# A change to a kernel

A Trainium2 kernel in Tile for eight cores. Each change is traced through the code before it is run; then its result is given, and at the end why.

## The inputs

From the reference program:

~~~python
D_MODEL = 1024
BATCH = 1
SEQ = 512
DEPTH = 1
PLE_DIM = 256
D_MIX = D_MODEL
CONV_WIDTH = D_MIX // 2
CONV_HEADS = 8
POOL_WIDTH = D_MIX - CONV_WIDTH
POOL_WINDOWS = (2, 4, 8, 16)
POOL_GROUP = POOL_WIDTH // len(POOL_WINDOWS)
IN_PROJ_WIDTH = 3 * CONV_WIDTH + POOL_WIDTH
CONV_K = 3
PEER_HEADS = 8
PEER_QDIM = 256
PEER_HALF = PEER_QDIM // 2
N_KEYS = 128
N_EXPERTS = N_KEYS * N_KEYS
PEER_TOPK = 16
TOKEN_BLOCK = 128
EPS = 1e-6
kernel_name = "hybrid_conv_pool_peer_block"
_drawn_inputs = setup_float32
def setup_float32(seed: int = 0) -> dict:
    key = jax.random.key(0)
    ks = jax.random.split(key, 20)
    f32 = jnp.float32
    def nrm(k, shape, scale):
        return jax.random.normal(k, shape, f32) * scale
    def gain(k, shape):
        return 1.0 + 0.05 * jax.random.normal(k, shape, f32)
    return {
        "x": nrm(ks[0], (BATCH, SEQ, D_MODEL), 1.0),
        "p": nrm(ks[1], (DEPTH, BATCH, SEQ, PLE_DIM), 1.0),
        "g_mix": gain(ks[2], (DEPTH, D_MODEL)),
        "w_in": nrm(ks[3], (DEPTH, D_MODEL, IN_PROJ_WIDTH), D_MODEL ** -0.5),
        "conv_w": nrm(ks[4], (DEPTH, CONV_K, CONV_WIDTH), CONV_K ** -0.5),
        "pool_w": nrm(ks[5], (DEPTH, len(POOL_WINDOWS), POOL_GROUP, POOL_GROUP), POOL_GROUP ** -0.5),
        "pool_scale": gain(ks[6], (DEPTH, POOL_WIDTH)),
        "w_o": nrm(ks[7], (DEPTH, D_MIX, D_MODEL), D_MIX ** -0.5),
        "g_ffn": gain(ks[8], (DEPTH, D_MODEL)),
        "w_q": nrm(ks[9], (DEPTH, D_MODEL, PEER_HEADS * PEER_QDIM), D_MODEL ** -0.5),
        "sub_keys": nrm(ks[10], (DEPTH, PEER_HEADS, 2, N_KEYS, PEER_HALF), PEER_HALF ** -0.5),
        "expert_u": nrm(ks[11], (DEPTH, N_EXPERTS, D_MODEL), D_MODEL ** -0.5),
        "expert_v": nrm(ks[12], (DEPTH, N_EXPERTS, D_MODEL), PEER_HEADS ** -0.5),
        "g_ple": gain(ks[13], (DEPTH, D_MODEL)),
        "w_ple_gate": nrm(ks[14], (DEPTH, D_MODEL, D_MODEL), D_MODEL ** -0.5),
        "w_ple_proj": nrm(ks[15], (DEPTH, PLE_DIM, D_MODEL), PLE_DIM ** -0.5),
        "g_final": gain(ks[16], (D_MODEL,)),
    }
def setup_float32(seed=0):
    import zlib
    import numpy as np
    out = dict(_drawn_inputs(seed))
    spreads = {}
    factors = {'g_ple': 7.703}
    for name, (base, spread) in spreads.items():
        noise = np.random.default_rng([zlib.crc32(name.encode()), seed]).standard_normal(out[name].shape)
        drawn = base * np.exp(spread * noise) if base else spread * noise
        out[name] = __import__('jax').numpy.asarray(drawn.astype(out[name].dtype))
    for name, factor in factors.items():
        out[name] = (out[name] * factor).astype(out[name].dtype)
    return out
def setup_inputs():
    return {k: jnp.asarray(v).astype(jnp.bfloat16) for k, v in setup_float32(0).items()}
~~~

## The kernel

This version passes the check below.

~~~python
import numpy as np
import ml_dtypes
import concourse.bass as bass
import concourse.tile as tile
from concourse import mybir
ALU = mybir.AluOpType
ACTF = mybir.ActivationFunctionType
BF = mybir.dt.bfloat16
F32 = mybir.dt.float32
I32 = mybir.dt.int32
G8 = [list(range(8))]
EPS = 1e-6
SEGS = ((0, 1, 16), (1, 1, 8), (2, 2, 5), (4, 4, 3), (8, 8, 1))
NU1 = 7
NXB = 16
NC_ = sum(na * nb for _, na, nb in SEGS)
def input_shard_spec():
    ax = ("core_a", "core_b", "hbm")
    return {
        "p": (None, None, ax, None),
        "conv_w": (None, None, ax),
        "w_q": (None, None, ax),
        "sub_keys": (None, ax, None, None, None),
    }
def _band():
    t = np.arange(512)
    out = np.zeros((8, 128, 5, 128), np.float32)
    for g in range(4):
        hw = 1 << g
        lo = np.clip(t - hw, 0, 512)
        hi = np.clip(t + hw, 0, 512)
        m = ((t[:, None] >= lo[None]) & (t[:, None] < hi[None])) / (hi - lo)[None] - np.eye(512)
        blk = lambda i, j: m[128 * i:128 * i + 128, 128 * j:128 * j + 128]
        tab = np.stack([blk(0, 0), blk(1, 1), blk(3, 3), blk(0, 1), blk(2, 1)], 1)
        out[2 * g:2 * g + 2] = tab[None]
    return out.astype(ml_dtypes.bfloat16).reshape(8, 128, 640)
def kernel(tc, ins, outs):
    nc = tc.nc
    out = outs[0]
    pid = nc.sync.partition_id()
    band_d = nc.inline_tensor(_band(), name="band_tab")
    ident_d = nc.inline_tensor(np.eye(128).astype(ml_dtypes.bfloat16), name="ident_tab")
    pair = (np.arange(128)[:, None] % 64 == np.arange(128)[None] % 64).astype(np.float32)
    pair_d = nc.inline_tensor(pair, name="pair_tab")
    quar = (np.arange(128)[:, None] % 32 == np.arange(128)[None] % 32).astype(np.float32)
    quar_d = nc.inline_tensor(quar, name="quar_tab")
    selT = np.zeros((128, 4, 64), np.float32)
    for c in range(4):
        for r in range(8):
            for q in range(16):
                selT[r * 16 + q, c, 16 * c + q] = 1
    sel_d = nc.inline_tensor(selT.astype(ml_dtypes.bfloat16).reshape(128, 256), name="sel_tab")
    from contextlib import ExitStack
    es = ExitStack()
    with es:
        per = es.enter_context(tc.sbuf_pool(name="per", bufs=1))
        psT = es.enter_context(tc.psum_pool(name="psT", bufs=1))
        psU = es.enter_context(tc.psum_pool(name="psU", bufs=1))
        xu = [psU.tile([128, 512], F32, name=f"xu{b}") for b in range(2)]
        psM = es.enter_context(tc.psum_pool(name="psM", bufs=2))
        psB = es.enter_context(tc.psum_pool(name="psB", bufs=3))
        def mm(shape=(128, 512)):
            return psM.tile(list(shape), F32, name="mm", tag="mm")
        def big(shape=(128, 512), dt=F32):
            return psB.tile(list(shape), dt, name="big", tag="big")
        def tr(shape):
            return psT.tile(list(shape), BF, name="tr", tag="tr")
        dma = nc.sync.dma_start
        ust = es.enter_context(tc.sbuf_pool(name="ust", bufs=7))
        early = tc.sbuf_pool(name="early", bufs=1)
        ea = early.__enter__()
        DEP = mybir.DependencyInfo(mybir.DependencyClass.Sync, mybir.DependencyReason.DATA)
        paced = []
        gate_dma = [None]
        def pdma(lag=4, eng=None, **kw):
            d = (eng or nc.sync).dma_start(**kw)
            if gate_dma[0] is not None:
                after(d, gate_dma[0])
            if len(paced) >= lag:
                tc.add_manual_dep(d.ins, paced[-lag].ins.name, DEP, reason="pacing")
            paced.append(d)
            return d
        def fill(n, prev=None):
            w = big()
            for _ in range(n):
                m = nc.tensor.matmul(w[:], lhsT=warm[:, 0:128], rhs=warm[:], start=True, stop=True)
                if prev is not None:
                    after(m, prev)
            return m
        def after(a, b):
            tc.add_manual_dep(a.ins, b.ins.name, DEP, reason="order")
        ident = per.tile([128, 128], BF, name="ident")
        dma(out=ident[:], in_=ident_d[:, :])
        eps_s = per.tile([128, 2], F32, name="eps_s")
        nc.vector.memset(eps_s[:, 0:1], EPS)
        nc.vector.memset(eps_s[:, 1:2], 4 * EPS)
        rs0 = per.tile([128, 1], F32, name="rs0")
        nc.scalar.activation(out=rs0[:], in_=eps_s[:, 0:1], func=ACTF.Sqrt)
        warm = per.tile([128, 512], BF, name="warm")
        nc.vector.memset(warm[:], 0.0)
        rows = ea.tile([16, 128], BF, name="rows")
        nc.vector.memset(rows[:], 0.0)
        dma(out=rows[0:8, :], in_=ins["g_mix"][0].rearrange("(k d) -> k d", d=128))
        dma(out=rows[8:12, :], in_=ins["pool_scale"][0].rearrange("(k d) -> k d", d=128))
        dma(out=rows[12:15, 0:64], in_=ins["conv_w"][0])
        x_sb = ea.tile([128, 4, 1024], BF, name="x_sb", tag="x8")
        xv = ins["x"][0].rearrange("(b p) d -> p b d", p=128)
        w_in = ea.tile([128, 8, 4, 64], BF, name="w_in")
        wiv = ins["w_in"][0].rearrange("(k d) (s c) -> d k s c", d=128, s=4)
        for j in range(4):
            (nc.scalar.dma_start if j % 2 == 0 else dma)(out=x_sb[:, j, :], in_=xv[:, j, :])
        for j, s in ((0, 1), (1, 0), (3, 3), (2, 2)):
            dma(out=w_in[:, :, j, :], in_=wiv[:, :, s, bass.ds(pid * 64, 64)])
        band = ea.tile([128, 5, 128], BF, name="band")
        pdma(out=band[:].rearrange("p a b -> p (a b)"), in_=band_d[bass.ds(pid, 1), :, :].rearrange("o p f -> (o p) f"))
        pwh = ea.tile([128, 8, 128], BF, name="pwh")
        pdma(out=pwh[64:128, :, :], in_=ins["pool_w"][0].rearrange("g (r c) d -> c (g r) d", c=64))
        x_own = ea.tile([128, 512], BF, name="x_own")
        for hf in range(2):
            pdma(out=x_own[64 * hf:64 * hf + 64, :], in_=ins["x"][0][bass.ds(pid * 64, 64), 512 * hf:512 * hf + 512])
        woc = ea.tile([128, 4, 1024], BF, name="woc")
        wocv = ins["w_o"][0][0:512].rearrange("(r g p) n -> g r p n", r=8, p=16)
        for g in range(4):
            pdma(out=woc[:, g, :], in_=wocv[g])
        wop = ea.tile([128, 4, 1024], BF, name="wop")
        wov = ins["w_o"][0][512:1024].rearrange("(g d) n -> d g n", d=128)
        for g in range(0, 4, 2):
            pdma(out=wop[:, g:g + 2, :], in_=wov[:, g:g + 2, :])
        pair_s = ea.tile([128, 128], F32, name="pair_s")
        rowb = lambda nm, src, lag=4: [pdma(lag=lag, out=nm[64 * hf:64 * hf + 64, :], in_=src[512 * hf:512 * hf + 512].unsqueeze(0).to_broadcast([64, 512])) for hf in range(2)]
        gf = ea.tile([128, 512], BF, name="gf")
        UT = per.tile([128, 16, 4, 128], F32, name="UT", tag="UT")
        uv = ins["expert_u"][0].rearrange("(c i j) d -> c j i d", c=8, j=128)
        us = []
        def load_u(i0, i1):
            for i in range(i0, i1):
                u = ust.tile([128, 1024], BF, name="u", tag="u")
                pdma(lag=99 if i < 7 else 3, out=u[:], in_=uv[bass.ds(pid, 1), :, i, :].rearrange("o p f -> (o p) f"))
                us.append(u)
        load_u(0, 1)
        iok_s = per.tile([128, 128], I32, name="iok_s")
        nc.gpsimd.iota(iok_s[:], pattern=[[1, 128]], base=0, channel_multiplier=0)
        iox_s = per.tile([128, 128, 16], BF, name="iox_s")
        nc.gpsimd.iota(iox_s[:], pattern=[[1, 128], [0, 16]], base=0, channel_multiplier=0, allow_small_or_imprecise_dtypes=True)
        identf = per.tile([128, 128], F32, name="identf")
        nc.gpsimd.tensor_copy(identf[:], ident[:])
        one_s = per.tile([128, 1], F32, name="one_s")
        nc.gpsimd.memset(one_s[:], 1.0)
        ones_f = ea.tile([128, 128], F32, name="ones_f")
        nc.gpsimd.memset(ones_f[:], 1.0)
        def rpow(dst, ssq, n, e=0):
            root = per.tile([128, n], F32, name="root", tag=f"root{n}")
            nc.scalar.activation(out=root[:], in_=ssq, func=ACTF.Sqrt, bias=eps_s[:, e:e + 1])
            nc.vector.reciprocal(dst, root[:])
        fill(7)
        cols_ps = tr((128, 16))
        nc.tensor.transpose(cols_ps[:], rows[:], ident[0:16, 0:16])
        cols = per.tile([128, 16], F32, name="cols")
        nc.vector.tensor_copy(cols[:], cols_ps[:])
        xT = ea.tile([128, 8, 512], BF, name="xT")
        ssq = per.tile([128, 4], F32, name="ssq")
        rstd = per.tile([128, 4], F32, name="rstd")
        row_ps = mm()
        for b in range(4):
            t = big((128, 8, 128), BF)
            for k in range(8):
                xm = nc.tensor.transpose(t[:, k, :], x_sb[:, b, 128 * k:128 * k + 128], ident[:])
            if b < 3:
                fill(3, xm)
            xTb = xT[:, :, 128 * b:128 * b + 128]
            nc.vector.tensor_copy(xTb[:, 0:4, :], t[:, 0:4, :])
            nc.vector.tensor_copy(xTb[:, 4:8, :], t[:, 4:8, :])
            sq = ea.tile([128, 1024], BF, name="sq", tag="sq")
            nc.scalar.activation(out=sq[:], in_=x_sb[:, b, :], func=ACTF.Square, scale=1.0 / 32, accum_out=ssq[:, b:b + 1])
        for b in (0, 1, 3, 2):
            wv = w_in[:, :, b, :]
            (nc.gpsimd if b % 2 else nc.vector).tensor_tensor(out=wv, in0=wv, in1=cols[:, 0:8].unsqueeze(2).to_broadcast([128, 8, 64]), op=ALU.mult)
        rpow(rstd[:], ssq[:], 4)
        cb_ps = mm()
        for k in range(8):
            cbm = nc.tensor.matmul(cb_ps[:], lhsT=w_in[:, k, 0:2, :].rearrange("p s c -> p (s c)"), rhs=xT[:, k, :], start=(k == 0), stop=(k == 7))
        fr = [cbm]
        def fchain(m):
            after(m, fr[0])
            fr[0] = m
        v_ps = big((128, 512))
        def v_mm(ks):
            for k in ks:
                fchain(nc.tensor.matmul(v_ps[:], lhsT=w_in[:, k, 2:4, :].rearrange("p s c -> p (s c)"), rhs=xT[:, k, :], start=(k == 0), stop=(k == 7)))
        v_mm(range(0, 4))
        for b in range(4):
            dgb = ea.tile([128, 128], F32, name="dgb", tag="dgb", bufs=4)
            nc.vector.tensor_scalar(out=dgb[:], in0=ones_f[:], scalar1=rstd[:, b:b + 1], scalar2=None, op0=ALU.mult)
            fchain(nc.tensor.transpose(row_ps[:, 128 * b:128 * b + 128], dgb[:], identf[:]))
        row = ea.tile([128, 512], F32, name="row")
        row2 = ea.tile([64, 512], F32, name="row2")
        nc.scalar.activation(out=row2[:], in_=row_ps[0:64, :], func=ACTF.Square)
        nc.scalar.activation(out=row[:], in_=row_ps[:], func=ACTF.Copy)
        v_mm(range(4, 8))
        uT = ea.tile([128, 512], BF, name="uT")
        nc.scalar.activation(out=uT[64:128, :], in_=v_ps[64:128, :], func=ACTF.Copy)
        c_sb = ea.tile([64, 512], F32, name="c_sb")
        nc.vector.tensor_tensor(out=c_sb[:], in0=row2[:], in1=cb_ps[0:64, :], op=ALU.mult)
        z = ea.tile([64, 514], BF, name="z")
        nc.gpsimd.memset(z[:, 0:1], 0.0)
        nc.gpsimd.memset(z[:, 513:514], 0.0)
        zm = nc.vector.tensor_tensor(out=z[:, 1:513], in0=c_sb[:], in1=v_ps[0:64, :], op=ALU.mult)
        fchain(fill(2))
        u_ps = tr((128, 4, 64))
        for b in range(4):
            fchain(nc.tensor.transpose(u_ps[:, b, :], uT[64:128, 128 * b:128 * b + 128], ident[64:128, 64:128]))
        u_sb = ea.tile([128, 4, 64], BF, name="u_sb")
        usm = nc.vector.tensor_tensor(out=u_sb[:], in0=u_ps[:], in1=rstd[:].unsqueeze(2).to_broadcast([128, 4, 64]), op=ALU.mult)
        after(usm, zm)
        b_sb = ea.tile([64, 512], F32, name="b_sb")
        after(nc.vector.tensor_tensor(out=b_sb[:], in0=row[64:128, :], in1=cb_ps[64:128, :], op=ALU.mult), usm)
        dg = ea.tile([64, 3, 64], BF, name="dg")
        for k in range(3):
            nc.gpsimd.tensor_scalar(out=dg[:, k, :], in0=ident[0:64, 0:64], scalar1=cols[0:64, 12 + k:13 + k], scalar2=None, op0=ALU.mult)
        pb0 = ea.tile([128, 4], F32, name="pb0")
        nc.gpsimd.partition_broadcast(pb0[:], identf[0:1, 0:4])
        yc_ps = mm()
        for k in range(3):
            fchain(nc.tensor.matmul(yc_ps[0:64, :], lhsT=dg[:, k, :], rhs=z[:, k:k + 512], start=(k == 0), stop=(k == 2)))
        yp_ps = big((128, 512))
        for b in range(4):
            steps = [(b, 0 if b == 0 else 2 if b == 3 else 1)]
            if b > 0:
                steps.append((b - 1, 3))
            if b < 3:
                steps.append((b + 1, 4))
            for n, (src, tb) in enumerate(steps):
                ym = nc.tensor.matmul(yp_ps[64:128, 128 * b:128 * b + 128], lhsT=u_sb[:, src, :], rhs=band[:, tb, :],
                                      start=(n == 0), stop=(n == len(steps) - 1))
                fchain(ym)
        yT = ea.tile([128, 512], BF, name="yT")
        nc.scalar.activation(out=yT[64:128, :], in_=yp_ps[64:128, :], func=ACTF.Copy)
        nc.vector.tensor_tensor(out=yT[0:64, :], in0=b_sb[:], in1=yc_ps[0:64, :], op=ALU.mult)
        gate_dma[0] = fill(1, ym)
        load_u(1, 3)
        rowb(gf, ins["g_ffn"][0], 99)
        pdma(lag=99, out=pair_s[:], in_=pair_d[:, :])
        load_u(3, 7)
        wq = ea.tile([128, 4, 2, 256], BF, name="wq")
        wqv = ins["w_q"][0].rearrange("(q p e) n -> p q e n", q=4, e=2)
        for q in range(4):
            pdma(lag=99, out=wq[:, q, :, :], in_=wqv[:, q, :, :])
        sk = per.tile([128, 2, 128], BF, name="sk")
        h_ps = mm()
        xom = nc.tensor.matmul(h_ps[:], lhsT=ident[:], rhs=x_own[:], start=True, stop=False, skip_group_check=True)
        after(xom, gate_dma[0])
        fr[0] = xom
        fchain(fill(3, xom))
        yTo = ea.tile([128, 8, 64], BF, name="yTo")
        yTc = ea.tile([128, 4, 64], BF, name="yTc")
        with tc.collective(replica_groups=G8, shared_outs=[yTo[64:128], yTc[:]], sems=2) as cc:
            inc = cc.remote_dma_broadcast_einops(yTc[:], yT[0:64, :], remote_sem=cc.sems[1], rearrange="R (g p) (S t) -> S (R p) g t", sizes={"p": 16})
            inc2 = cc.remote_dma_broadcast_einops(yTo[64:128], yT[64:128, :], remote_sem=cc.sems[0], rearrange="R p (S t) -> S p R t")
            cc.wait_inc(cc.sems[1], inc, acquire=[yTc[:]])
            cc.wait_inc(cc.sems[0], inc2, acquire=[yTo[64:128]])
        py_ps = big((128, 4, 64))
        def conv_mm(rs):
            for r in rs:
                for hf in range(2):
                    fchain(nc.tensor.matmul(h_ps[64 * hf:64 * hf + 64, :], lhsT=yTc[:, r, :], rhs=woc[:, r, 512 * hf:512 * hf + 512],
                                            start=False, stop=False, skip_group_check=True))
        conv_mm((0, 1))
        for g in range(4):
            for rr in range(2):
                fchain(nc.tensor.matmul(py_ps[:, g, :], lhsT=pwh[64:128, 2 * g + rr, :], rhs=yTo[64:128, 2 * g + rr, :], start=(rr == 0), stop=(rr == 1)))
        conv_mm((2, 3))
        yP = ea.tile([128, 4, 64], BF, name="yP")
        nc.vector.tensor_tensor(out=yP[:], in0=py_ps[:], in1=cols[:, 8:12].unsqueeze(2).to_broadcast([128, 4, 64]), op=ALU.mult)
        for g in range(4):
            for hf in range(2):
                hm = nc.tensor.matmul(h_ps[64 * hf:64 * hf + 64, :], lhsT=yP[:, g, :], rhs=wop[:, g, 512 * hf:512 * hf + 512],
                                 start=False, stop=(g == 3), skip_group_check=True)
        def row_rstd(src, nm, mat=pair_s, tie=lambda m: None, half=False, ps=None):
            s1 = per.tile([128, 1], F32, name="s1" + nm)
            sq = per.tile([128, 512], BF, name="sq2", tag="sq2")
            nc.scalar.activation(out=sq[:, 0:src.shape[-1]], in_=src, func=ACTF.Square, scale=(2.0 if half else 1.0) / 32, accum_out=s1[:])
            sp = ps() if ps else psT.tile([128, 1], F32, name="sp", tag="tr")
            m = nc.tensor.matmul(sp[:, 0:1], lhsT=mat[:], rhs=s1[:], start=True, stop=True)
            tie(m)
            r = per.tile([128, 1], F32, name="r" + nm)
            rpow(r[:], sp[:, 0:1], 1, 1 if half else 0)
            return r, m
        r2, spm = row_rstd(h_ps[:], "ffn")
        hg = per.tile([128, 512], F32, name="hg")
        nc.vector.tensor_tensor(out=hg[:], in0=gf[:], in1=h_ps[:], op=ALU.mult)
        h = per.tile([128, 512], F32, name="h")
        nc.scalar.activation(out=h[:], in_=h_ps[:], func=ACTF.Copy)
        hq = [per.tile([128, 256], F32, name=f"hq{g}") for g in range(2)]
        for g in range(2):
            for qd in range(4):
                dma(out=hq[g][32 * qd:32 * qd + 32, :], in_=h[64 * (qd // 2) + 32 * g:64 * (qd // 2) + 32 * g + 32, 256 * (qd % 2):256 * (qd % 2) + 256])
        xn2 = per.tile([128, 512], BF, name="xn2")
        nc.vector.tensor_scalar(out=xn2[:], in0=hg[:], scalar1=r2[:], scalar2=None, op0=ALU.mult)
        dma(out=sk[:], in_=ins["sub_keys"][0, 0].rearrange("p n c -> n p c"))
        XR = per.tile([128, 4, 1024], BF, name="XR", tag="Vb")
        for hf in range(2):
            dma(out=XR[0:128:32, :, 512 * hf:512 * hf + 512], in_=xn2[64 * hf + 48:64 * hf + 64, :])
        t = psT.tile([128, 2, 128], F32, name="trf", tag="tr")
        for c in range(2):
            xm = nc.tensor.transpose(t[:, c, :], xn2[:].bitcast(F32)[:, 128 * c:128 * c + 128], identf[:])
        xn2T = per.tile([128, 2, 2, 64], F32, name="xn2T")
        nc.vector.tensor_copy(xn2T[:].rearrange("p h c t -> p c h t"), t[:].rearrange("p c (h t) -> p c h t", h=2))
        X2 = [per.tile([128, 8, 128], BF, name=f"X2{n}") for n in range(4)]
        with tc.collective(replica_groups=G8, shared_outs=[x[:] for x in X2], sems=4) as cc:
            xb = xn2T[:].rearrange("p h c t -> p (h c t)").bitcast(BF)
            for n in range(4):
                inc = cc.remote_dma_broadcast_einops(X2[n][:], xb[:, 128 * n:128 * n + 128], remote_sem=cc.sems[n], repeat="R p f -> S p R f")
                cc.wait_inc(cc.sems[n], inc, acquire=[X2[n][:]])
        X2v = [x[:].rearrange("p r (t e) -> p r t e", e=2) for x in X2]
        def xk(k):
            return X2v[k // 2][:, :, :, k % 2]
        aH = per.tile([128, 3, 16, 8, 16], BF, name="aH")
        UTb = UT[:].rearrange("p i q j -> p (i q j)").bitcast(BF).rearrange("p (i q j e) -> p i q j e", i=16, q=4, e=2)
        pe_last = [None]
        def chain(m):
            if pe_last[0] is not None:
                after(m, pe_last[0])
            pe_last[0] = m
        act_last = [None]
        def achain(m):
            if act_last[0] is not None:
                after(m, act_last[0])
            act_last[0] = m
        v_last = [None]
        def vchain(m):
            if v_last[0] is not None:
                after(m, v_last[0])
            v_last[0] = m
        def u_block(i, prev=None):
            t = xu[i % 2][:].rearrange("p (q j) -> p q j", q=4)
            for q in range(4):
                um = m = nc.tensor.transpose(t[:, q, :], us[i][:].bitcast(F32)[:, 128 * q:128 * q + 128], identf[:])
                if prev is None:
                    chain(m)
                else:
                    after(m, prev)
            if i == 5:
                nc.vector.tensor_copy(UT[:, i, :, :], t)
            else:
                m = nc.scalar.copy(UT[:, i, :, :], t)
                if prev is None:
                    achain(m)
            return um
        def h_block(i, mid=None):
            hp = mm()
            for k in range(8):
                if k == 4 and mid is not None:
                    mid()
                m = nc.tensor.matmul(hp[:, 0:384].rearrange("p (r t) -> p r t", r=8), lhsT=UTb[:, i, k // 2, :, k % 2], rhs=xk(k)[:, :, 0:48],
                                     start=(k == 0), stop=(k == 7))
                chain(m)
            achain(nc.scalar.activation(out=aH[:, :, i, :, :].rearrange("p c r q -> p r c q"), in_=hp[:, 0:384].rearrange("p (r c q) -> p r c q", r=8, c=3), func=ACTF.Gelu_apprx_tanh))
        for i in range(NU1):
            um = u_block(i, hm if i < 2 else spm if i < 4 else xm)
        skT = per.tile([128, 2, 128], BF, name="skT")
        t = tr((128, 2, 128))
        qm0 = None
        q_ps = [mm(), big()]
        for kh in range(4):
            for p in range(2):
                for k in range(2 * kh, 2 * kh + 2):
                    m = qm = nc.tensor.matmul(q_ps[p][:].rearrange("p (r t) -> p r t", r=8), lhsT=wq[:, k // 2, k % 2, 128 * p:128 * p + 128],
                                     rhs=xk(k), start=(k == 0), stop=(k == 7))
                    chain(m)
                    qm0 = qm if k == 0 and p == 0 else qm0
                    if qm0 is qm:
                        after(qm, um)
        early.__exit__(None, None, None)
        late = es.enter_context(tc.sbuf_pool(name="late", bufs=1, reuse_waits="tile"))
        qT = late.tile([128, 2, 512], BF, name="qT", tag="Gr2")
        Xb = []
        def spread(n):
            for _ in range(n):
                t_ = len(Xb)
                if t_ < 16:
                    Xb.append(late.tile([128, 1024], BF, name=f"Xb{t_}", tag="Xb", bufs=NXB))
                    nc.gpsimd.partition_broadcast(Xb[t_][:], XR[32 * (t_ // 4):32 * (t_ // 4) + 1, t_ % 4, :])
        spread(NXB)
        gate_dma[0] = qm0
        for p in range(2):
            chain(nc.tensor.transpose(t[:, p, :], sk[:, p, :], ident[:]))
        nc.vector.tensor_copy(skT[:], t[:])
        load_u(7, 14)
        sel = per.tile([128, 4, 64], BF, name="sel")
        pdma(lag=2, out=sel[:].rearrange("p a b -> p (a b)"), in_=sel_d[:, :])
        V = per.tile([128, 12, 1024], BF, name="V")
        Vb = per.tile([128, 4, 1024], BF, name="Vb", tag="Vb")
        vv = ins["expert_v"][0].rearrange("(c i j) d -> c j i d", c=8, j=128)
        def load_v(i0, i1):
            for i in range(i0, i1):
                pdma(lag=4, out=V[:, i, :] if i < 12 else Vb[:, i - 12, :], in_=vv[bass.ds(pid, 1), :, i, :].rearrange("o p f -> (o p) f"))
        load_v(0, 11)
        load_u(14, 16)
        load_v(11, 16)
        pT_in = per.tile([64, 256], BF, name="pT_in")
        pdma(lag=2, out=pT_in[:], in_=ins["p"][0, 0])
        rowq = lambda nm, src: [pdma(lag=2, out=nm[32 * qd:32 * qd + 32, :], in_=src[256 * qd:256 * qd + 256].unsqueeze(0).to_broadcast([32, 256])) for qd in range(4)]
        gpleB = per.tile([128, 256], BF, name="gpleB")
        rowq(gpleB, ins["g_ple"][0])
        gfinB = per.tile([128, 256], BF, name="gfinB")
        rowq(gfinB, ins["g_final"])
        quar_s = per.tile([128, 128], F32, name="quar_s")
        pdma(lag=2, out=quar_s[:], in_=quar_d[:, :])
        sp = late.tile([128, 2, 4, 128], F32, name="sp", tag="sp")
        def s_block(p):
            s_ps = big((128, 4, 128))
            for b in range(4):
                m = nc.tensor.matmul(s_ps[:, b, :], lhsT=qT[:, p, 128 * b:128 * b + 128], rhs=skT[:, p, :], start=True, stop=True)
                chain(m)
            nc.vector.scalar_tensor_tensor(out=sp[:, p, :, :].bitcast(I32), in0=s_ps[:].bitcast(I32), scalar=-128,
                                           in1=iok_s[:].unsqueeze(1).to_broadcast([128, 4, 128]), op0=ALU.bitwise_and, op1=ALU.bitwise_or)
        qT_ev = []
        for p in range(2):
            qT_ev.append(nc.scalar.activation(out=qT[:, p, :].rearrange("c (b S q) -> c S b q", S=8, b=4), in_=q_ps[p][:].rearrange("c (S b q) -> c S b q", S=8, b=4), func=ACTF.Copy))
        for i in range(6):
            if i + 3 >= NU1:
                u_block(i + 3)
            if i == 0:
                h_block(0, mid=lambda: s_block(0))
                s_block(1)
            else:
                h_block(i)
        v16 = per.tile([128, 8, 16], F32, name="v16")
        for p in range(2):
            for b in range(4):
                m = 2 * b + p
                nc.vector.max(out=v16[:, m, 0:8], in_=sp[:, p, b, :])
                nc.vector.match_replace(out=sp[:, p, b, :], in_to_replace=v16[:, m, 0:8], in_values=sp[:, p, b, :], imm_value=-3.0e38)
                nc.vector.max(out=v16[:, m, 8:16], in_=sp[:, p, b, :])
        v4 = v16[:].rearrange("a (b p) k -> a b p k", p=2)
        code = per.tile([128, 2, 4, 16], I32, name="code")
        vi = v16[:].bitcast(I32).rearrange("a (b p) k -> a b p k", p=2)
        nc.vector.tensor_scalar(out=code[:, 0, :, :], in0=vi[:, :, 0, :], scalar1=127, scalar2=7, op0=ALU.bitwise_and, op1=ALU.logical_shift_left)
        nc.vector.tensor_scalar(out=code[:, 1, :, :], in0=vi[:, :, 1, :], scalar1=127, scalar2=None, op0=ALU.bitwise_and)
        cs = per.tile([128, 4, NC_], F32, name="cs")
        cd = per.tile([128, 4, NC_], I32, name="cd")
        o = 0
        for a0, na, nb in SEGS:
            def bc(x0, x1):
                return (x0[:, :, a0:a0 + na].unsqueeze(3).to_broadcast([128, 4, na, nb]),
                        x1[:, :, 0:nb].unsqueeze(2).to_broadcast([128, 4, na, nb]))
            i0, i1 = bc(v4[:, :, 0, :], v4[:, :, 1, :])
            nc.vector.tensor_tensor(out=cs[:, :, o:o + na * nb].rearrange("p b (x y) -> p b x y", x=na), in0=i0, in1=i1, op=ALU.add)
            i0, i1 = bc(code[:, 0, :, :], code[:, 1, :, :])
            nc.vector.tensor_tensor(out=cd[:, :, o:o + na * nb].rearrange("p b (x y) -> p b x y", x=na), in0=i0, in1=i1, op=ALU.bitwise_or)
            o += na * nb
        cmx = per.tile([128, 4], F32, name="cmx")
        mx = nc.vector.tensor_copy(cmx[:], cs[:, :, 0])
        nc.vector.scalar_tensor_tensor(out=cs[:], in0=cs[:], scalar=1.0, in1=cmx[:].unsqueeze(2).to_broadcast([128, 4, NC_]),
                                       op0=ALU.subtract, op1=ALU.subtract)
        nc.vector.scalar_tensor_tensor(out=cs[:].bitcast(I32), in0=cs[:].bitcast(I32), scalar=-16384, in1=cd[:],
                                       op0=ALU.bitwise_and, op1=ALU.bitwise_or)
        tv = per.tile([128, 4, 16], F32, name="tv")
        for b in range(4):
            nc.vector.max(out=tv[:, b, 0:8], in_=cs[:, b, :])
            nc.vector.match_replace(out=cs[:, b, :], in_to_replace=tv[:, b, 0:8], in_values=cs[:, b, :], imm_value=-3.0e38)
            nc.vector.max(out=tv[:, b, 8:16], in_=cs[:, b, :])
        tvi = tv[:].bitcast(I32)
        ij = per.tile([128, 2, 4, 16], I32, name="ij")
        nc.vector.tensor_scalar(out=ij[:, 0, :, :], in0=tvi, scalar1=7, scalar2=127, op0=ALU.logical_shift_right, op1=ALU.bitwise_and)
        nc.vector.tensor_scalar(out=ij[:, 1, :, :], in0=tvi, scalar1=127, scalar2=None, op0=ALU.bitwise_and)
        tc_ = per.tile([128, 4, 16], F32, name="tc_")
        nc.vector.tensor_scalar(out=tc_[:].bitcast(I32), in0=tvi, scalar1=-16384, scalar2=8192, op0=ALU.bitwise_and, op1=ALU.bitwise_or)
        ex = per.tile([128, 4, 16], F32, name="ex")
        nc.scalar.activation(out=ex[:], in_=tc_[:], func=ACTF.Exp, bias=one_s[:])
        zs = per.tile([128, 4], F32, name="zs")
        nc.vector.reduce_sum(out=zs[:], in_=ex[:], axis=mybir.AxisListType.X)
        rz = per.tile([128, 4], F32, name="rz")
        nc.vector.reciprocal(rz[:], zs[:])
        L = per.tile([128, 4, 3, 16], BF, name="L")
        nc.vector.tensor_copy(L[:, :, 0:2, :], ij[:].rearrange("p v b k -> p b v k"))
        nc.vector.tensor_tensor(out=L[:, :, 2, :], in0=ex[:], in1=rz[:].unsqueeze(2).to_broadcast([128, 4, 16]), op=ALU.mult)
        LT = per.tile([48, 8, 4, 16], BF, name="LT")
        t = tr((48, 4, 128))
        def lt_block():
            for b in range(4):
                m = nc.tensor.transpose(t[:, b, :], L[:, b, :, :].rearrange("p v k -> p (v k)"), ident[:])
                chain(m)
        u_block(9)
        h_block(6)
        u_block(10)
        h_block(7, mid=lt_block)
        nc.vector.tensor_copy(LT[:].rearrange("p S b q -> p b S q"), t[:].rearrange("p b (S q) -> p b S q", S=8))
        hhl = [per.tile([128, 2, 256], BF, name=f"hhl{g}") for g in range(2)]
        for g in range(2):
            nc.vector.tensor_copy(hhl[g][:, 0, :], hq[g][:])
            nc.vector.tensor_tensor(out=hhl[g][:, 1, :], in0=hq[g][:], in1=hhl[g][:, 0, :], op=ALU.subtract)
        LTo = per.tile([128, 3, 64], BF, name="LTo")
        with tc.collective(replica_groups=G8, shared_outs=[LTo[:]], sems=1) as cc:
            inc = cc.remote_dma_broadcast_einops(LTo[:], LT[:].rearrange("p S b q -> p (S b q)"), remote_sem=cc.sems[0],
                                                 rearrange="R (v k) (S t) -> S (R k) v t", sizes={"k": 16, "v": 3})
            cc.wait_inc(cc.sems[0], inc, acquire=[LTo[:]])
        idf = per.tile([128, 16], F32, name="idf")
        nc.vector.scalar_tensor_tensor(out=idf[:], in0=LTo[:, 0, 48:64], scalar=128.0, in1=LTo[:, 1, 48:64], op0=ALU.mult, op1=ALU.add)
        idx = per.tile([128, 16], I32, name="idx")
        nc.vector.tensor_copy(idx[:], idf[:])
        gw = per.tile([128, 16], F32, name="gw")
        nc.vector.tensor_copy(gw[:], LTo[:, 2, 48:64])
        Gz = per.tile([128, 16, 32], BF, name="Gz")
        nc.gpsimd.memset(Gz[:], 0.0)
        hs = per.tile([128, 16], F32, name="hs")
        gact = per.tile([128, 16], F32, name="gact")
        Ug, Vg = [], []
        def fetch(dst, tab, t):
            nc.gpsimd.indirect_dma_start(out=dst, out_offset=None, in_=ins[tab][0], in_offset=bass.IndirectOffsetOnAxis(ap=idx[:, t:t + 1], axis=0))
        def fetch_u(n=1):
            for _ in range(n):
                if len(Ug) < 16:
                    g = ust.tile([128, 1024], BF, name="u", tag="u")
                    fetch(g[:], "expert_u", len(Ug))
                    Ug.append(g)
        vslot = []
        def fetch_v(n=1):
            for _ in range(n):
                t = len(Vg)
                if t < 16:
                    if t % 2 == 0:
                        tag = ("A", "A", "B", "B", "Gs", "Gs", "A0", "sp")[t // 2]
                        vslot.append(late.tile([128, 2, 1024], BF, name=f"vg{t}", tag=tag, bufs=2 if tag in ("A", "B", "Gs") else 1))
                    dst = vslot[-1][:, t % 2, :]
                    fetch(dst, "expert_v", t)
                    Vg.append(dst)
        def token_dot(t):
            m = nc.vector.scalar_tensor_tensor(out=Xb[t][:], in0=Xb[t][:], scalar=1.0, in1=Ug[t][:], op0=ALU.mult, op1=ALU.mult, accum_out=hs[:, t:t + 1])
            after(m, pe_last[0])
            vchain(m)
            fetch_u()
            if t > 8:
                fetch_v(2)
            if t % 8 == 7:
                sl = slice(t - 7, t + 1)
                achain(nc.scalar.activation(out=gact[:, sl], in_=hs[:, sl], func=ACTF.Gelu_apprx_tanh))
                gz = Gz[:].rearrange("p t m -> p (t m)")[:, 33 * (t - 7) + 16:33 * t + 17:33]
                nc.vector.tensor_tensor(out=gz, in0=gact[:, sl], in1=gw[:, sl], op=ALU.mult)
        def tokens():
            for t in range(16):
                token_dot(t)
                yield
        toks = tokens()
        Gr = [late.tile([128, 8, 256], BF, name=f"Gr{c}") for c in range(3)]
        Pc = [g[:].rearrange("p r f -> p (r f)")[:, 0:1024] for g in Gr]
        def gate_mul(c, parts=1):
            n = 16 // parts
            for i in range(0, 16, n):
                av = aH[:, c, i:i + n, :, :]
                vchain(nc.vector.tensor_tensor(out=av, in0=av, in1=Gr[c][:, :, 16 * i:16 * i + 16 * n].rearrange("p r (i t) -> p i r t", t=16), op=ALU.mult))
        def v_steps(c):
            P = reuse[:, 14336 + 1024 * (c % 2):15360 + 1024 * (c % 2)]
            for hf in range(2):
                vp = big()
                for i in range(16):
                    m = nc.tensor.matmul(vp[:], lhsT=aH[:, c, i, :, :].rearrange("p r q -> p (r q)"), rhs=(V[:, i, 512 * hf:512 * hf + 512] if i < 12 else Vb[:, i - 12, 512 * hf:512 * hf + 512]),
                                         start=(i == 0), stop=(i == 15))
                    chain(m)
                    if i == 15:
                        if hf == 0 and c < 2:
                            vchain(nc.vector.tensor_copy(P[:, 0:512], vp[:]))
                        else:
                            achain(nc.scalar.activation(out=P[:, 512 * hf:512 * hf + 512], in_=vp[:], func=ACTF.Copy))
                    yield P
        step = [0]
        def run(g, n=99):
            for _ in range(n):
                if next(g, None) is None:
                    return
                step[0] += 1
                if step[0] % 4 == 0:
                    next(toks, None)
        def send(c):
            P = reuse[:, 14336 + 1024 * (c % 2):15360 + 1024 * (c % 2)]
            w = 512 if c == 2 else 1024
            with tc.collective(replica_groups=G8, shared_outs=[Pc[c]], sems=1024 // w) as cc:
                for n in range(1024 // w):
                    inc = cc.remote_dma_broadcast_einops(Pc[c][:, w * n:w * n + w], P[:, w * n:w * n + w], remote_sem=cc.sems[n], rearrange="R (S q) f -> S (R q) f")
                    cc.wait_inc(cc.sems[n], inc, acquire=[Pc[c][:, w * n:w * n + w]])
        with tc.collective(replica_groups=G8, shared_outs=[g[:] for g in Gr], sems=3) as cc:
            def grid(c):
                A0 = late.tile([128, 128, 16], BF, name="A0", tag="A0", bufs=1)
                A = late.tile([128, 128, 16], BF, name="A", tag="A", bufs=2)
                B = late.tile([128, 128, 16], BF, name="B", tag="B", bufs=2)
                def bcl(v):
                    return LTo[:, v, 16 * c:16 * c + 16].unsqueeze(1).to_broadcast([128, 128, 16])
                nc.vector.tensor_tensor(out=A0[:], in0=iox_s[:], in1=bcl(0), op=ALU.is_equal)
                nc.vector.tensor_tensor(out=A[:], in0=A0[:], in1=bcl(2), op=ALU.mult)
                nc.vector.tensor_tensor(out=B[:], in0=iox_s[:], in1=bcl(1), op=ALU.is_equal)
                Gs = late.tile([128, 8, 256], BF, name="Gs", tag="Gs", bufs=2)
                Gsv = Gs[:].rearrange("p r (i t) -> p (r i) t", t=16)
                for q in range(4):
                    gp = big((128, 4, 128))
                    for tt in range(4):
                        m = nc.tensor.matmul(gp[:, tt, :], lhsT=B[:, :, 4 * q + tt], rhs=A[:, :, 4 * q + tt], start=True, stop=True)
                        chain(m)
                    achain(nc.scalar.activation(out=Gsv[:, :, 4 * q:4 * q + 4], in_=gp[:].rearrange("p t i -> p i t"), func=ACTF.Copy))
                    if q == 3:
                        inc = cc.remote_dma_broadcast_einops(Gr[c][:], Gs[:], remote_sem=cc.sems[c], rearrange="R p S f -> S p R f")
                        cc.wait_inc(cc.sems[c], inc, acquire=[Gr[c][:]])
                    yield
            subs = (x for c in range(3) for x in grid(c))
            for i in range(8, 16):
                if i + 3 < 16:
                    u_block(i + 3)
                h_block(i, mid=(lambda: next(subs, None)) if i > 9 else None)
                if i > 9:
                    next(subs, None)
                fetch_u(2 if i < 10 else 1)
            for _ in subs:
                pass
            reuse = per.tile([128, 16384], BF, name="reuse", tag="UT")
            gate_mul(0, 4)
            v0 = v_steps(0)
            run(v0, 24)
            gate_mul(1)
            run(v0)
        wpp = reuse[:, 0:2048].rearrange("p (k n) -> p k n", k=2)
        pdma(out=wpp, in_=ins["w_ple_proj"][0].rearrange("(k d) n -> d k n", d=128))
        wg = reuse[:, 2048:10240].rearrange("p (q e n) -> p q e n", q=4, e=2)
        wgv = ins["w_ple_gate"][0].rearrange("(q p e) n -> p q e n", q=4, e=2)
        for q in range(4):
            for e in range(2):
                pdma(lag=2, out=wg[:, q, e, :], in_=wgv[:, q, e, :])
        send(0)
        v1 = v_steps(1)
        run(v1, 20)
        t = tr((128, 2, 64))
        for k in range(2):
            chain(nc.tensor.transpose(t[:, k, :], pT_in[:, 128 * k:128 * k + 128], ident[0:64, 0:64]))
        ppT = per.tile([128, 2, 64], BF, name="ppT")
        nc.vector.tensor_copy(ppT[:], t[:])
        run(v1, 4)
        gate_mul(2)
        run(v1)
        send(1)
        fetch_v(16)
        v2 = v_steps(2)
        run(v2, 8)
        pphq = []
        for g in range(2):
            pp_ps = big((128, 256))
            for k in range(2):
                for qd in range(4):
                    chain(nc.tensor.matmul(pp_ps[32 * qd:32 * qd + 32, :], lhsT=ppT[:, k, 32 * g:32 * g + 32], rhs=wpp[:, k, 256 * qd:256 * qd + 256],
                                           start=(k == 0), stop=(k == 1), tile_position=(0, 32 * qd)))
            pph = late.tile([128, 256], BF, name=f"pph{g}")
            nc.vector.tensor_scalar(out=pph[:], in0=pp_ps[:], scalar1=0.5, scalar2=None, op0=ALU.mult)
            pphq.append(pph)
        fin = reuse[:, 10240:14336].rearrange("p (h f) -> p h f", h=4)
        def add_h(o, g):
            for n in range(2):
                chain(nc.tensor.matmul(o[:], lhsT=ident[:], rhs=hhl[g][:, n, :], start=(n == 0), stop=False, skip_group_check=True))
        def add_p(o, c, w, last):
            for qd in range(4):
                chain(nc.tensor.matmul(o[32 * qd:32 * qd + 32, :], lhsT=sel[:, w, 0:32], rhs=Pc[c][:, 256 * qd:256 * qd + 256],
                                       start=False, stop=last, skip_group_check=True, tile_position=(0, 32 * qd)))
        def finish(o, g, idle):
            hb = late.tile([128, 256], BF, name=f"hb{g}", tag="hb")
            nc.vector.tensor_tensor(out=hb[:], in0=gpleB[:], in1=o[:], op=ALU.mult)
            s1m = idle(0)
            t = psT.tile([128, 128], F32, name="trf", tag="tr")
            chain(nc.tensor.transpose(t[:], hb[:].bitcast(F32), identf[:]))
            hT = late.tile([128, 128], F32, name=f"hT{g}", tag="hT")
            nc.vector.tensor_copy(hT[:], t[:])
            r3, _ = row_rstd(o[:], f"ple{g}", mat=quar_s, tie=chain, half=True, ps=big)
            hTv = hT[:].bitcast(BF).rearrange("p (q m e) -> p q m e", q=4, e=2)
            h2p = late.tile([128, 256], BF, name=f"h2p{g}", tag="h2p")
            nc.vector.tensor_tensor(out=h2p[:], in0=pphq[g][:], in1=o[:], op=ALU.add)
            idle(1)
            gt_ps = mm((128, 256))
            for k in range(8):
                for qo in range(4):
                    chain(nc.tensor.matmul(gt_ps[32 * qo:32 * qo + 32, :], lhsT=hTv[:, k // 2, :, k % 2], rhs=wg[:, k // 2, k % 2, 256 * qo:256 * qo + 256],
                                           start=(k == 0), stop=(k == 7), tile_position=(0, 32 * qo)))
            th = late.tile([128, 256], BF, name=f"th{g}", tag="th")
            nc.scalar.activation(out=th[:], in_=gt_ps[:], func=ACTF.Tanh, scale=r3[:])
            nc.vector.tensor_tensor(out=th[:], in0=th[:], in1=pphq[g][:], op=ALU.mult)
            h3 = late.tile([128, 256], BF, name=f"h3{g}", tag="h3")
            nc.vector.tensor_tensor(out=h3[:], in0=th[:], in1=h2p[:], op=ALU.add)
            hg_ = late.tile([128, 256], BF, name=f"hg{g}", tag="hg")
            nc.vector.tensor_tensor(out=hg_[:], in0=h3[:], in1=gfinB[:], op=ALU.mult)
            idle(2)
            r4, _ = row_rstd(h3[:], f"fin{g}", mat=quar_s, tie=chain, ps=big)
            res = late.tile([128, 256], BF, name=f"res{g}")
            nc.vector.tensor_scalar(out=res[:], in0=hg_[:], scalar1=r4[:], scalar2=None, op0=ALU.mult)
            return res
        def gather(cc, g, res):
            incs = []
            for hf in range(2):
                for qd in range(4):
                    inc = cc.remote_dma_broadcast_einops(fin[:, 2 * g + hf, 256 * qd:256 * qd + 256], res[32 * qd + 16 * hf:32 * qd + 16 * hf + 16, :],
                                                         remote_sem=cc.sems[4 * g + 2 * hf + qd // 2], repeat="R p f -> S (R p) f")
                    incs.append(inc)
            for n in range(4):
                cc.wait_inc(cc.sems[4 * g + n], incs[2 * n] + incs[2 * n + 1], acquire=[fin[:, 2 * g + n // 2, 512 * (n % 2):512 * (n % 2) + 512]])
        o_ps = mm((128, 256))
        add_h(o_ps, 0)
        add_p(o_ps, 0, 0, False)
        run(v2, 1)
        add_p(o_ps, 1, 1, True)
        resA = finish(o_ps, 0, lambda n: run(v2, (4, 5, 9)[n]))
        run(v2)
        for _ in toks:
            pass
        oB_ps = mm((128, 256))
        add_h(oB_ps, 1)
        for t in range(16):
            for qd in range(4):
                chain(nc.tensor.matmul(oB_ps[32 * qd:32 * qd + 32, :], lhsT=Gz[:, t, :], rhs=Vg[t][:, 256 * qd:256 * qd + 256],
                                       start=False, stop=False, skip_group_check=True, tile_position=(0, 32 * qd)))
        send(2)
        with tc.collective(replica_groups=G8, shared_outs=[fin], sems=8) as cc:
            gather(cc, 0, resA)
            add_p(oB_ps, 2, 0, True)
            def idle(n):
                for _ in range((1, 1, 0)[n]):
                    chain(fill(1))
            gather(cc, 1, finish(oB_ps, 1, idle))
        for g in range(2):
            ov = out[0].rearrange("(r c t) f -> c r t f", r=8, c=4)
            for n in range(4):
                cols = slice(512 * (n % 2), 512 * (n % 2) + 512)
                dma(out=ov[2 * g + n // 2][:, :, cols], in_=fin[:, 2 * g + n // 2, cols])
~~~

## The check

Each version is built for the chip and then run in the instruction-level simulator with its race detector on. The run must end, and the outputs must be finite and agree with the reference within bounds. A version can fail by a data race, a semaphore race, a deadlock, NaN or inf, wrong values, a read of memory that it has not written, or a refusal by the build. The simulator fills memory that was never written with NaN and refuses most reads of bytes that still belong to an earlier tile. Tile gives a tile its slot at its first write; tiles of one tag take their slots in the order in which the code first writes them, while other ready work may be reordered; a deadlock over slots is found when the kernel is built.

## Change 1, to the kernel above

~~~diff
--- before.py
+++ after.py
@@ -148,9 +148,11 @@
         nc.gpsimd.memset(one_s[:], 1.0)
         ones_f = ea.tile([128, 128], F32, name="ones_f")
         nc.gpsimd.memset(ones_f[:], 1.0)
-        def rpow(dst, ssq, n, e=0):
+        def rpow(dst, ssq, n, e=0, tab=False):
             root = per.tile([128, n], F32, name="root", tag=f"root{n}")
-            nc.scalar.activation(out=root[:], in_=ssq, func=ACTF.Sqrt, bias=eps_s[:, e:e + 1])
+            m = nc.scalar.activation(out=root[:], in_=ssq, func=ACTF.Sqrt, bias=eps_s[:, e:e + 1])
+            if tab:
+                achain(m)
             nc.vector.reciprocal(dst, root[:])
         fill(7)
         cols_ps = tr((128, 16))
@@ -275,15 +277,19 @@
             for hf in range(2):
                 hm = nc.tensor.matmul(h_ps[64 * hf:64 * hf + 64, :], lhsT=yP[:, g, :], rhs=wop[:, g, 512 * hf:512 * hf + 512],
                                  start=False, stop=(g == 3), skip_group_check=True)
+        def table(f):
+            achain(nc.scalar.activation(out=rs0[:], in_=eps_s[:, 0:1], func=f))
         def row_rstd(src, nm, mat=pair_s, tie=lambda m: None, half=False, ps=None):
             s1 = per.tile([128, 1], F32, name="s1" + nm)
             sq = per.tile([128, 512], BF, name="sq2", tag="sq2")
-            nc.scalar.activation(out=sq[:, 0:src.shape[-1]], in_=src, func=ACTF.Square, scale=(2.0 if half else 1.0) / 32, accum_out=s1[:])
+            m = nc.scalar.activation(out=sq[:, 0:src.shape[-1]], in_=src, func=ACTF.Square, scale=(2.0 if half else 1.0) / 32, accum_out=s1[:])
+            if ps:
+                achain(m)
             sp = ps() if ps else psT.tile([128, 1], F32, name="sp", tag="tr")
             m = nc.tensor.matmul(sp[:, 0:1], lhsT=mat[:], rhs=s1[:], start=True, stop=True)
             tie(m)
             r = per.tile([128, 1], F32, name="r" + nm)
-            rpow(r[:], sp[:, 0:1], 1, 1 if half else 0)
+            rpow(r[:], sp[:, 0:1], 1, 1 if half else 0, ps is not None)
             return r, m
         r2, spm = row_rstd(h_ps[:], "ffn")
         hg = per.tile([128, 512], F32, name="hg")
@@ -511,27 +517,37 @@
         def fetch_u(n=1):
             for _ in range(n):
                 if len(Ug) < 16:
-                    g = ust.tile([128, 1024], BF, name="u", tag="u")
-                    fetch(g[:], "expert_u", len(Ug))
+                    t = len(Ug)
+                    if t < 7 or t == 15:
+                        g = ust.tile([128, 1024], BF, name="u", tag="u")[:]
+                    else:
+                        if t % 2:
+                            tag = ("sp", "A0", "A", "B")[(t - 7) // 2]
+                            uslot.append(late.tile([128, 2, 1024], BF, name=f"ug{t}", tag=tag, bufs=2 if tag in ("A", "B") else 1))
+                        g = uslot[-1][:, (t + 1) % 2, :]
+                    fetch(g, "expert_u", t)
                     Ug.append(g)
-        vslot = []
+        vslot, uslot = [], []
         def fetch_v(n=1):
             for _ in range(n):
                 t = len(Vg)
                 if t < 16:
-                    if t % 2 == 0:
-                        tag = ("A", "A", "B", "B", "Gs", "Gs", "A0", "sp")[t // 2]
-                        vslot.append(late.tile([128, 2, 1024], BF, name=f"vg{t}", tag=tag, bufs=2 if tag in ("A", "B", "Gs") else 1))
-                    dst = vslot[-1][:, t % 2, :]
+                    if t < 4:
+                        if t % 2 == 0:
+                            vslot.append(late.tile([128, 2, 1024], BF, name=f"vg{t}", tag="Gs", bufs=2))
+                        dst = vslot[-1][:, t % 2, :]
+                    else:
+                        dst = late.tile([128, 1024], BF, name=f"vg{t}", tag="Xb", bufs=NXB)[:]
                     fetch(dst, "expert_v", t)
                     Vg.append(dst)
         def token_dot(t):
-            m = nc.vector.scalar_tensor_tensor(out=Xb[t][:], in0=Xb[t][:], scalar=1.0, in1=Ug[t][:], op0=ALU.mult, op1=ALU.mult, accum_out=hs[:, t:t + 1])
+            m = nc.vector.scalar_tensor_tensor(out=Xb[t][:], in0=Xb[t][:], scalar=1.0, in1=Ug[t], op0=ALU.mult, op1=ALU.mult, accum_out=hs[:, t:t + 1])
             after(m, pe_last[0])
             vchain(m)
-            fetch_u()
-            if t > 8:
-                fetch_v(2)
+            if t == 0:
+                fetch_u()
+            elif t < 13:
+                fetch_v()
             if t % 8 == 7:
                 sl = slice(t - 7, t + 1)
                 achain(nc.scalar.activation(out=gact[:, sl], in_=hs[:, sl], func=ACTF.Gelu_apprx_tanh))
@@ -569,7 +585,7 @@
                 if next(g, None) is None:
                     return
                 step[0] += 1
-                if step[0] % 4 == 0:
+                if step[0] % 5 == 0:
                     next(toks, None)
         def send(c):
             P = reuse[:, 14336 + 1024 * (c % 2):15360 + 1024 * (c % 2)]
@@ -607,13 +623,15 @@
                 h_block(i, mid=(lambda: next(subs, None)) if i > 9 else None)
                 if i > 9:
                     next(subs, None)
-                fetch_u(2 if i < 10 else 1)
+                fetch_u(2)
+                if i > 10:
+                    next(toks)
             for _ in subs:
                 pass
             reuse = per.tile([128, 16384], BF, name="reuse", tag="UT")
             gate_mul(0, 4)
             v0 = v_steps(0)
-            run(v0, 24)
+            run(v0, 13)
             gate_mul(1)
             run(v0)
         wpp = reuse[:, 0:2048].rearrange("p (k n) -> p k n", k=2)
@@ -625,19 +643,21 @@
                 pdma(lag=2, out=wg[:, q, e, :], in_=wgv[:, q, e, :])
         send(0)
         v1 = v_steps(1)
-        run(v1, 20)
+        run(v1, 16)
         t = tr((128, 2, 64))
         for k in range(2):
             chain(nc.tensor.transpose(t[:, k, :], pT_in[:, 128 * k:128 * k + 128], ident[0:64, 0:64]))
         ppT = per.tile([128, 2, 64], BF, name="ppT")
         nc.vector.tensor_copy(ppT[:], t[:])
-        run(v1, 4)
         gate_mul(2)
         run(v1)
         send(1)
         fetch_v(16)
         v2 = v_steps(2)
         run(v2, 8)
+        for _ in toks:
+            pass
+        table(ACTF.Sqrt)
         pphq = []
         for g in range(2):
             pp_ps = big((128, 256))
@@ -665,6 +685,7 @@
             hT = late.tile([128, 128], F32, name=f"hT{g}", tag="hT")
             nc.vector.tensor_copy(hT[:], t[:])
             r3, _ = row_rstd(o[:], f"ple{g}", mat=quar_s, tie=chain, half=True, ps=big)
+            table(ACTF.Tanh)
             hTv = hT[:].bitcast(BF).rearrange("p (q m e) -> p q m e", q=4, e=2)
             h2p = late.tile([128, 256], BF, name=f"h2p{g}", tag="h2p")
             nc.vector.tensor_tensor(out=h2p[:], in0=pphq[g][:], in1=o[:], op=ALU.add)
@@ -675,7 +696,8 @@
                     chain(nc.tensor.matmul(gt_ps[32 * qo:32 * qo + 32, :], lhsT=hTv[:, k // 2, :, k % 2], rhs=wg[:, k // 2, k % 2, 256 * qo:256 * qo + 256],
                                            start=(k == 0), stop=(k == 7), tile_position=(0, 32 * qo)))
             th = late.tile([128, 256], BF, name=f"th{g}", tag="th")
-            nc.scalar.activation(out=th[:], in_=gt_ps[:], func=ACTF.Tanh, scale=r3[:])
+            achain(nc.scalar.activation(out=th[:], in_=gt_ps[:], func=ACTF.Tanh, scale=r3[:]))
+            table(ACTF.Sqrt)
             nc.vector.tensor_tensor(out=th[:], in0=th[:], in1=pphq[g][:], op=ALU.mult)
             h3 = late.tile([128, 256], BF, name=f"h3{g}", tag="h3")
             nc.vector.tensor_tensor(out=h3[:], in0=th[:], in1=h2p[:], op=ALU.add)
@@ -702,8 +724,6 @@
         add_p(o_ps, 1, 1, True)
         resA = finish(o_ps, 0, lambda n: run(v2, (4, 5, 9)[n]))
         run(v2)
-        for _ in toks:
-            pass
         oB_ps = mm((128, 256))
         add_h(oB_ps, 1)
         for t in range(16):
~~~

### Trace

1. The hunks, in order.
 - `rpow` gains `tab`, which puts its Sqrt on the ScalarE chain.
 - New `table(f)` writes `rs0` from `eps_s`. `row_rstd` chains its Square when `ps` is given.
 - `fetch_u`: t<7 and t==15 stay in tag "u" (7 slots). t=7..14 go in pairs into `late` tags "sp", "A0", "A", "B" (bufs 1, 1, 2, 2).
 - `fetch_v`: t<4 goes into two "Gs" tiles, t=4..15 into "Xb" (16 slots).
 - `token_dot`: reads `Ug[t]` as an access pattern; `fetch_u()` only at t=0, one `fetch_v()` at t=1..12.
 - `run` advances a token every 5 steps, not every 4.
 - The i loop: `fetch_u(2)` on every trip, `next(toks)` for i>10.
 - Step counts of `v0` and `v1` change; the tokens are drained before `table(ACTF.Sqrt)`.
 - Further `table` calls and an `achain` on Tanh in `finish`; the later drain is removed.

2. Names and order on ScalarE. `table` and `row_rstd` are defined before `achain` in the text. Does any call reach `achain` early? The first `rpow` call has `tab=False`, and `row_rstd(h_ps[:], "ffn")` has `ps=None`, so neither calls it. The calls in `finish` come after `def achain`. `rs0` is a [128,1] F32 tile in `per`, and `eps_s[:, 0:1]` was set by `nc.vector.memset(eps_s[:, 0:1], EPS)`. The new links all point to ScalarE instructions traced earlier, so they add no backward edge.

3. Sizes and indices of the new gather targets. The tile is [128,2,1024] BF, 4096 bytes per partition. `sp` is 2·4·128·4 = 4096, and `A0`, `A`, `B` are 128·16·2 = 4096, so no slot grows. For t=7, `(7-7)//2`=0 gives "sp" and half `(7+1)%2`=0; t=8 takes half 1. t=9,10 take "A0", t=11,12 "A", t=13,14 "B". An Xb tile is [128,1024] BF, the shape of the new `vg` tiles. `Ug[t]` is now an access pattern in both branches, and `in1=Ug[t]` matches.

4. The loop, counted by hand. `len(Ug)` starts at 0, and grids advance two steps a trip from i=10.
 - i=8: Ug 0,1. i=9: Ug 2,3.
 - i=10: grid 0, q=0 and q=1; Ug 4,5.
 - i=11: grid 0, q=2 and q=3; Ug 6,7; token 0, which fetches Ug 8.
 - i=12: grid 1 starts in `mid`, q=0, then q=1; Ug 9,10; token 1, fetching Vg 0.
 - i=13: grid 1, q=2 and q=3; Ug 11,12; token 2, Vg 1.
 - i=14: grid 2 starts in `mid`, q=0, then q=1; Ug 13,14; token 3, Vg 2.
 - i=15: grid 2, q=2 and q=3; Ug 15; token 4, Vg 3.
 Tokens 5 to 15 are traced after the loop.

5. Tag "u". Ug 6 is the 23rd tile of 7 slots, so it likely needs `us[15]` released. That read is `u_block(15)` at i=12, after Ug 6 is traced at i=11. Does `u_block(15)` wait on Ug 6? Its transposes hang on `chain` from earlier PE work, and its copy goes into `UT[:, 15]`; no token is among these. Ug 15 needs Ug 0 released, which token 0 does. The tag is sound.

6. Tag "sp". The tile `sp` is last read by the `max` instructions that fill `v16`, and `LTo`, hence `idx`, derives from those. Ug 7 follows, and no later `sp` tile exists. Closed.

7. Tag "A0", bufs=1. First writes in code order: A0 of grid 0 (i=10), A0 of grid 1 (i=12), `ug9` (i=12), A0 of grid 2 (i=14). Grid 1's A0 is read by `nc.vector.tensor_tensor(out=A[:], in0=A0[:], ...)` and then frees, so `ug9` can get the slot. When does `ug9` free it? Its readers are `token_dot(9)` through half 0 and `token_dot(10)` through half 1. Grid 2's `nc.vector.tensor_tensor(out=A0[:], in0=iox_s[:], in1=bcl(0), op=ALU.is_equal)` must wait for both.

8. Can `token_dot(9)` run before grid 2? Only tokens 0 to 4 are traced in the loop. Token 9 comes from `run`, inside the `v_steps` work, and carries `after(m, pe_last[0])`. At that point `pe_last[0]` is a `v_steps` matmul. Each such matmul follows the previous one through `chain(m)`, back through grid 2's `nc.tensor.matmul(gp[:, tt, :], lhsT=B[:, :, 4 * q + tt], rhs=A[:, :, 4 * q + tt], ...)`. Those matmuls read grid 2's `A`, which is computed from grid 2's `A0`.
 The cycle is: A0 of grid 2 waits for `ug9`'s release, which waits for token 9, then a `v_steps` matmul, then grid 2's matmuls, then `A`, then A0 of grid 2.

9. Could reordering avoid it? Tiles of one tag are first written in code order, so the gather into `ug9` cannot slip behind grid 2's A0. A second slot does not exist: `grid` and `fetch_u` both give "A0" `bufs=1`. Dropping the extra `fetch_u()` of token 0 from the count would make i=12 fetch Ug 8 and 9, so `ug9` would still fall between grid 1 and grid 2. The before version reached "A0" only at `vg12`, from `if t > 8: fetch_v(2)`, with all three grids traced. The cycle stands.

10. Tag "A", bufs=2: A of grid 0, A of grid 1, `ug11` (i=13), A of grid 2 (i=14). `ug11` takes the slot grid 0 frees and grid 2 takes grid 1's, freed by grid 1's matmuls. There is no cycle here. Tag "B": `ug13` is traced at i=14 after grid 2's B; it takes grid 1's slot. Closed.

11. Tag "Gs", bufs=2: Gs of grids 0 and 1, `vg0` (i=12), Gs of grid 2 (i=14), `vg2` (i=14). `vg0` takes grid 0's slot after its broadcast, and grid 2's Gs takes grid 1's. `vg2` waits for grid 2's broadcast, traced at i=15, which needs neither `vg0` nor `vg2` read. This tag adds nothing of its own.

12. Tag "Xb": Vg t for t=4..15 takes the place of Xb[t-4], freed by token t-4. Token 5 fetches Vg 4 after token 0, and token 12 fetches Vg 11. `fetch_v(16)` asks for Vg up to 15, whose slot needs token 11. The matmuls that read `Vg` come after the drain in any case, and `Gz` is filled there by tokens 7 and 15. No value fault shows.

13. Weighing. The riskiest sharing is `ug9` in the single "A0" slot between grids 1 and 2, and it does not close: its release lies behind PE work that needs grid 2's A0. It holds on every schedule, because first writes of a tag keep code order. No race, unwritten read or illegal operand was found ahead of it. The forecast is a deadlock over slots, expected to be found when the kernel is built.

Verdict before the run: it deadlocks (chance of passing: 4 in 100).

### Result

The version deadlocked.

~~~text
concourse.bass_interp.DeadlockException: Deadlock detected!
Tile reuse_1101 (needed by I-1175, InstDMACopy from kernel.py::76) is waiting for a slot of tag 'UT' of pool 'per' (bufs=1); all of that tag's slots are held by UT_160.
Tile A0_1033 (needed by I-1036, InstTensorTensor from kernel.py::604) is waiting for a slot of tag 'A0' (without tag= or offset=, a tile's tag is its name) of pool 'late' (bufs=1); all of that tag's slots are held by ug9_981.
Tile vg7_1148 (needed by I-1151, InstDMACopy from kernel.py::516) is waiting for a slot of tag 'Xb' of pool 'late' (bufs=16); all of that tag's slots are held by Xb10_532, Xb11_534, Xb12_536, Xb13_538, Xb14_540, Xb15_542, Xb3_518, Xb4_520, Xb5_522, Xb6_524, Xb7_526, Xb8_528, Xb9_530, vg4_1113, vg5_1123, vg6_1134.
If the tiles on a line above must be live at the same time, raise bufs= for their tag or give some of them another tag.
Core 0, ins I-1037, InstTensorTensor from kernel.py::605 deadlocked waiting for instruction I-1036, InstTensorTensor from kernel.py::604 to complete in instruction I-1037
Core 0, ins I-1041, InstMatmult from kernel.py::612 deadlocked waiting for instruction I-1037, InstTensorTensor from kernel.py::605 to complete in instruction I-1041
Core 0, ins I-1042, InstMatmult from kernel.py::612 deadlocked waiting for instruction I-1037, InstTensorTensor from kernel.py::605 to complete in instruction I-1042
Core 0, ins I-1042, InstMatmult from kernel.py::612 deadlocked waiting for instruction I-1041, InstMatmult from kernel.py::612 to start in instruction I-1042
Core 0, ins I-1043, InstMatmult from kernel.py::612 deadlocked waiting for instruction I-1042, InstMatmult from kernel.py::612 to start in instruction I-1043
Core 0, ins I-1044, InstMatmult from kernel.py::612 deadlocked waiting for instruct
~~~

## Trying a fix

Steps 7 to 9 found it: `A0_1033`, needed by I-1036 at line 604, waits for the "A0" slot held by `ug9_981`, and the cut list shows I-1037 and I-1041 stalled behind it. `UT` and `Xb` waits follow. The pair must enter "A0" after grid 2.

~~~diff
--- before.py
+++ after.py
@@ -523,5 +523,5 @@
                     else:
                         if t % 2:
-                            tag = ("sp", "A0", "A", "B")[(t - 7) // 2]
+                            tag = ("sp", "A", "B", "A0")[(t - 7) // 2]
                             uslot.append(late.tile([128, 2, 1024], BF, name=f"ug{t}", tag=tag, bufs=2 if tag in ("A", "B") else 1))
                         g = uslot[-1][:, (t + 1) % 2, :]
~~~

`ug9` and `ug11` now take the slots that grid 0 frees in "A" and "B", leaving grid 1's slots for grid 2. `ug13` enters "A0" at i=14, after grid 2's A0, which its own `A` releases. Tile sizes and slot counts stay the same. The early `vg2` needs only grid 2's broadcast, and tokens 5 to 15 finish before `fetch_v(16)`. The remaining risk is a second fault, in `Gs` or the new ScalarE chain, hidden by the deadlock. Chance of passing: 87 in 100.

The patched version passed the check.

The run confirms that reordering the tags removes the deadlock, and that neither "Gs" nor the new ScalarE chain hid a second fault from the check; the patched version was not run on a chip. The patch cures the fault and keeps every early gather. `ug9` now waits for grid 0's matmuls instead of grid 1's read of `A0`.

## Why change 1 failed

The deciding rule is stated with the check: tiles of one tag are first written in code order. In a tag of one slot, a borrowing tile that is first written before a later round's tile must therefore be freed by work that does not need that round.

Before the change `fetch_u` used only tag "u", and `vg12` reached "A0" only at token 15, after all grids. In "A" and "B" the second slot lets the borrowed tile and grid 2's tile stand side by side.

On a chip. The build stops while the instructions are being ordered, so no program exists and nothing reaches a chip.

The trace in hindsight. The forecast before the run was right, and by the true cause. Steps 7 and 8 decided it, and step 9 closed the way out by reordering; their counts hold when recounted. The message's Xb line, with Xb3 still held and vg4 to vg6 placed, agrees with step 12's mapping. The message lists no tile waiting for a slot of tags "A", "B" or "Gs", which agrees with steps 10 and 11. The patched version bears this out: it traces `ug9` at the same trip, but in "A", and only `ug13` borrows "A0", after grid 2's `A0`.

To carry over. When a prefetch borrows the single-slot tag of a tile written once per round, count trip by trip whether its first write falls before that of a later round's tile. If it does, check whether its reader is chained behind work that needs that later round.
